# A change to a kernel

A Trainium2 kernel in raw Bass. Each change is traced through the code before it is run; then its result is given, and at the end why.

## The inputs

From the reference program:

~~~python
D_MODEL = 1024
BATCH = 1
SEQ = 128
DEPTH = 1
DEC_BATCH = 1
DEC_SEQ = 512
PAST_LEN = 128
GRID_W = 64
NA_HEADS = 8
NA_HEAD_DIM = 64
NA_WIDTH = NA_HEADS * NA_HEAD_DIM
NA_KH = 8
NA_KW = 16
NA_QB = 16
NA_KB = NA_QB + NA_KW
NA_SCALE = NA_HEAD_DIM ** -0.5
Q_BLOCK = 128
M_HEADS = 4
M_DK = 128
M_DV = 128
M_WIDTH = M_HEADS * M_DV
M_CHUNK = 128
M_SCALE = M_DK ** -0.5
M_F_BIAS_LO = 3.0
M_F_BIAS_HI = 6.0
CONV_WIDTH = 512
CONV_K = 3
D_FF = ((8 * D_MODEL // 3 + 255) // 256) * 256
N_BRANCH = 3
N_MOD = 6
EPS = 1e-6
NEG = -1e30
SPLITS = ([NA_WIDTH] * 3
          + [M_HEADS * M_DK, M_HEADS * M_DK, M_WIDTH, M_WIDTH, 2 * M_HEADS, 2 * M_HEADS]
          + [CONV_WIDTH] * 3
          + [N_BRANCH * D_MODEL])
D_IN = sum(SPLITS)
SPLIT_IDX = np.cumsum(SPLITS)[:-1].tolist()
kernel_name = 'hybrid_na_mlstm_conv_diffusion_step'
~~~

The reference program's inputs, by name, type and shape:

~~~text
x_prompt: float32 [1, 128, 1024]
x_sample: float32 [1, 512, 1024]
c: float32 [1, 1024]
cache_k: float32 [1, 1, 8, 128, 64]
cache_v: float32 [1, 1, 8, 128, 64]
state_C: float32 [1, 1, 2, 4, 128, 128]
state_n: float32 [1, 1, 2, 4, 128]
state_m: float32 [1, 1, 2, 4]
c_ctx: float32 [1024]
w_ada: float32 [1, 1024, 6144]
b_ada: float32 [1, 6144]
g_pre_mix: float32 [1, 1024]
g_post_mix: float32 [1, 1024]
g_pre_ffn: float32 [1, 1024]
g_post_ffn: float32 [1, 1024]
w_in: float32 [1, 1024, 8208]
b_gate: float32 [1, 3072]
m_b_i: float32 [1, 2, 4]
m_b_f: float32 [1, 2, 4]
na_rpb: float32 [1, 8, 15, 31]
m_norm_g: float32 [1, 512]
conv_w: float32 [1, 3, 512]
w_br_na: float32 [1, 512, 1024]
w_br_m: float32 [1, 512, 1024]
w_br_cv: float32 [1, 512, 1024]
w_out: float32 [1, 1024, 1024]
w_ffn_gate: float32 [1, 1024, 2816]
w_ffn_up: float32 [1, 1024, 2816]
w_ffn_down: float32 [1, 2816, 1024]
~~~

## The kernel

This version passes the check below. Parts that the changes do not touch are left out, as marked.

~~~python
import concourse.bass as bass
from concourse import mybir
from contextlib import ExitStack
F32 = mybir.dt.float32
F32R = mybir.dt.float32r
ALU = mybir.AluOpType
ACT = mybir.ActivationFunctionType
X = mybir.AxisListType.X
P = 128
D = 1024
KD = D // P
CTX, LAT = 128, 512
T = LAT + CTX
HT = T // 2
TT = T // P
EPS = 1e-6
HEADS, DH = 8, 64
GRID, ROWS = 64, LAT // 64
QB, KB, KW = 16, 32, 16
# ... lines 20 to 29 left out
UW = 256
BIG = 1e30
ROOM = 212832
# ... lines 33 to 35 left out
C_CB, C_CC, C_CX, C_GATE = 3600, 4112, 4624, 5136
R_BADA, R_GPM, R_GPF, R_BG, R_MG, R_CW, R_C, R_GPO = 0, 48, 56, 64, 88, 92, 104, 120
NROWS = 136
DOWN_TILES = [2] + [4] * ((FK - 2) // 4)
DOWN_FIRST = [sum(DOWN_TILES[:i]) for i in range(len(DOWN_TILES))]
ADA_AHEAD, ADA_PER_GATE = 2, {2: (0, 0, 0, 0), 0: (1, 4, 4, 4), 1: (4, 4, 1, 0)}
# ... lines 42 to 49 stand in the diff
    for kind in ("mq", "mk"):
        for p in range(2):
            u.append((kind, p, KD, UW))
    u.append(("mv", 0, KD, 512))
    u.append(("mif", 0, KD, P))
    for p in range(2):
        u += [("cc", p, KD, UW), ("cx", p, KD, UW), ("cb", p, KD, UW)]
    late = [("ada", (m, j), KD, P) for m in (2, 4, 3) for j in range(KD)]
    for b in (2, 0, 1):
        if b == 0:
            u += [("mo", 0, KD, UW), ("mo", 1, KD, UW)] + [late.pop(0) for _ in range(ADA_AHEAD)]
        for i in range(4):
            u.append(("gate", (b, i), KD, UW))
            u.append(("br", (b, i), 4, UW))
            u += [late.pop(0) for _ in range(ADA_PER_GATE[b][i])]
    for c in range(2):
        u.append(("out", (c,), KD, 512))
    u += [("fg", 0, KD, UW), ("fu", 0, KD, UW)]
# ... lines 68 to 71 left out
UNITS = weight_units()
# ... lines 73 to 76 left out
FIRST_ADA = 8
def parts_of(n):
    kind, _, kc, w = UNITS[n]
# ... lines 80 to 82 left out
BLOCKS = [(n, p) for n in range(len(UNITS)) for p in range(parts_of(n))]
BLOCK_OF = {np_: b for b, np_ in enumerate(BLOCKS)}
def block_shape(b):
    kind, _, kc, w = UNITS[BLOCKS[b][0]]
# ... lines 87 to 91 left out
UNIT_OF = {(k, w): n for n, (k, w, _, _) in enumerate(UNITS)}
NA_UNITS = ([("lat", hp, j) for hp in (0, 1) for j in range(NQB)] + [("ctx", 0, 0)]
            + [("lat", hp, j) for hp in (2, 3) for j in range(NQB)] + [("ctx", 1, 0)])
ML_UNITS = []
# ... lines 96 to 107 left out
def make_plan():
    plan, groups = [], []
    def group(kind, unit, *what, bank=None):
        g = len(groups)
        groups.append(dict(kind=kind, unit=unit, what=what, eng=drain_engine(kind, what),
                           bank=g % 4 if bank is None else bank))
        plan.append(("group", g))
        return g
# ... lines 116 to 121 left out
    def use(n, *parts):
# ... lines 123 to 125 left out
    def split_to(end):
        while ahead[0] < min(end, len(BLOCKS)):
            b = ahead[0]
            ahead[0] += 1
            plan.append(("split", b))
            if is_ada(b) and UNITS[BLOCKS[b][0]][1][1] == KD - 1:
                plan.append(("ada_fin", UNITS[BLOCKS[b][0]][1][0]))
    held = []
    side = []
    def unit(n):
        kind, which = UNITS[n][:2]
        for j, emit in enumerate(tiles(n)):
            later = 0
            if kind == "gate" and which[0] != 2:
                g0 = BLOCK_OF[n, 0]
                adas = ADA_PER_GATE[which[0]][which[1]]
                split_to(g0 + 3 + [adas // 2, (3 * adas + 3) // 4, adas, adas + (which != (1, 3))][j])
                if j % 2 == 0:
                    plan.append(("use", g0 + j // 2))
            elif kind == "br" and which[0] != 2 and which != (1, 3) and j == 0:
                split_to(BLOCK_OF[n, 0] + 3 + ADA_PER_GATE[which[0]][which[1]])
                plan.append(("use", BLOCK_OF[n, 0]))
            elif UNITS[n][:2] == ("br", (1, 3)):
                if j == 0:
                    plan.append(("use", BLOCK_OF[n, 0]))
                if j < 2:
                    plan.append(("out_split", j, j + 1))
                else:
                    split_to(BLOCK_OF[n, 0] + j)
            elif j % 2 == 0 and j // 2 < parts_of(n):
                plan.append(("use", BLOCK_OF[n, j // 2]))
                later = BLOCK_OF[n, j // 2] + BLOCKS_HELD
                if kind not in ("cb", "cc", "cx", "gate", "br"):
                    split_to(later)
# ... lines 160 to 163 left out
            if UNITS[n][:2] == ("cc", 0) and j == 0:
                plan.append(("mstat",))
            if UNITS[n][:2] == ("cc", 0) and j == 2:
# ... lines 167 to 173 stand in the diff
            if held:
                plan.append(held.pop())
            if side and j == 1 and UNITS[n][0] in ("q", "k", "mq", "mk"):
                plan.append(("half", len(groups)))
                plan.extend(side.pop(0))
            split_to(later)
            if UNITS[n][:2] == ("cx", 0) and j == 0:
                plan.append(("mexp",))
            emit()
            x = groups[-1]
# ... lines 184 to 219 stand in the diff
    plan.append(("kc",))
    plan.append(("bias0",))
    plan.append(("vout",))
    n = FIRST_ADA + 1
    while UNITS[n][0] != "out":
        kind, which = UNITS[n][0], UNITS[n][1]
        if kind != "ada":
            if kind == "mif":
                for s in side:
                    plan.extend(s)
                side = []
                group("kout", n)
                plan.append(("na_end",))
            elif kind == "mv":
                for t in range(TT):
                    for j in range(4):
# ... lines 236 to 242 stand in the diff
                        else:
                            group("mv", n, t)
                        if t == TT - 1:
                            split_to(BLOCK_OF[n, j] + BLOCKS_HELD + 1)
# ... lines 247 to 249 left out
                plan.append(("out_split", 2, 4))
            if UNITS[n][:2] == ("br", (0, 3)):
                plan.append(("ada_rows", 2))
# ... lines 253 to 262 stand in the diff
            assert not side
            for c in range(TT):
                side.append([("hm", 0, c)])
        if kind == "mo" and which == 1:
            for c in range(TT + 2):
                side.append([("hm", 1, c)] * (c < TT) + [("hm", 2, c - 2)] * (c >= 2))
        n += 1
    plan.append(("out_start",))
    for j in range(4):
        use(UNIT_OF[("out", (0,))], j)
        for t in range(TT):
            if j == 3:
                group("out", UNIT_OF[("out", (0,))], 0, t, bank=(4, 1, 2, 3, 0)[t])
# ... lines 276 to 281 left out
    for t in range(3):
        for stage, lag in (("resid", 4), ("square2", 5), ("scale2", 6), ("turn2", 9), ("split2", 10)):
            slots.setdefault(4 * t + lag, []).append((stage, t))
    m = UNIT_OF[("out", (1,))]
    ff0 = BLOCK_OF[UNIT_OF[("fg", 0)], 0]
    split_to(BLOCK_OF[m, 3] + 1)
    for t in range(TT):
        for j in range(4):
            if t == 0:
                plan.append(("use", BLOCK_OF[m, j]))
# ... lines 292 to 299 stand in the diff
            plan += slots.pop(4 * t + j, [])
            if 4 * t + j == 9:
# ... lines 302 to 314 stand in the diff
    plan += [("tsum",), ("tsplit", 0)]
    ff_group("fg", 0, 0, 1)
    plan += [("tsplit", 1), ("wsum", 0)]
    ff_group("fg", 0, 1, 1)
    plan += [("wop", 0, 0), ("wop", 0, 1), ("tsplit", 2)]
    ff_group("fu", 0, 0, 1)
    plan += [("wop", 0, 2), ("wop", 0, 3)]
    ff_group("fu", 0, 1, 1)
    plan += [("tsplit", 3), ("wop", 0, 4), ("wop", 0, 5)]
    d0 = BLOCK_OF[UNIT_OF[("down", (0, 0))], 0]
    for w in range(WU):
        for q in range(7):
# ... lines 327 to 335 left out
            if w == WU - 1:
                if q == 1:
                    plan += [("down_start", piece) for piece in FIRST_DOWN[0]]
                    split_to(d0 + 1)
# ... lines 340 to 366 left out
def drains(eng, g):
    return sum(1 for x in GROUPS[:g + 1] if x["eng"] == eng)
# ... lines 369 to 378 left out
    if UNITS[n][0] in ("mv", "out") and p < 3:
# ... lines 380 to 385 left out
    kind, which = UNITS[n][:2]
# ... lines 387 to 401 left out
def place(kind, which, part):
# ... lines 403 to 416 left out
    return "w_in", 0, dict(q=C_NAQ, k=C_NAK, mq=C_MQ, mk=C_MK, mo=C_MO, cc=C_CC, cx=C_CX,
                           cb=C_CB)[kind] + which * UW + part * P
# ... lines 419 to 422 left out
def ada_slot(n):
    return n % 2
# ... lines 425 to 428 left out
def gid(kind, which, *what):
    return LAST[(kind, which, what)]
def program(nc, a, out, vline, gline, xline):
    ctx = ExitStack()
    with ctx:
# ... lines 434 to 454 left out
        (cst, cols, mod, half_bg, cond, small, gcol, adarow, gbias, neghalf, selr), R1 = chain(
            R0, ("cst", [P, 640], F32), ("cols", [P, NROWS], F32), ("mod", [P, 4, KD, 2], F32),
            ("half_bg", [P, 24], F32), ("cond", [P, KD, 32], F32),
            ("small", [P, 64], F32), ("gcol", [P, 2, 2, KD], F32), ("adarow", [P, 2, UW], F32), ("gbias", [RW, 3], F32),
            ("neghalf", [P, 8], F32), ("selr", [P, RW], F32R))
        ident = cst[:, 0:128]
        sel = cst[:, 128:130]
# ... lines 462 to 470 left out
        (mq, mk, mv, att), _ = chain(
            MQ, ("mq", [P, MH, T], F32), ("mk", [P, MH, T], F32), ("mv", [P, TT, MH, 129], F32),
            ("att", [P, 4, T], F32))
# ... lines 474 to 477 left out
        ada0 = at("ada0", [P, FIRST_ADA, KD * UW], ROOM - FIRST_ADA * KD * UW * 4)
# ... lines 479 to 485 left out
        MG = _e - 5120 - 20480
        cu = at("cu", [P, 2, T], MG)
        t1 = at("t1", [P, 2, T], MG + 5120)
# ... lines 489 to 514 left out
        ps = ctx.enter_context(nc.psum_tensor("ps", [P, 8, 512], F32))
# ... lines 516 to 522 left out
        ada_in = [sem(f"ada_in{i}") for i in range(FIRST_ADA)]
# ... lines 524 to 531 left out
        gemm_done, part_done, first_done, act_drain, dve_drain = sems("gemm_done part_done first_done act_drain dve_drain")
# ... lines 533 to 536 left out
        mod_in, h_aff, h_hid, h_lod = sems("mod_in h_aff h_hid h_lod")
# ... lines 538 to 590 left out
        def wait_release(eng, b):
            kind, value = RELEASE[b]
            eng.wait_ge(dict(gemm=gemm_done, part=part_done, first=first_done)[kind], value)
# ... lines 594 to 616 left out
        def _(sp):
            sp.dma_start(cols[:, :], a["cols"]).then_inc(cols_in, 16)
            def load(b):
                if D0 <= b < D0 + BLOCKS_HELD:
                    sp.wait_ge(flo_done, 7 * (WU - 2 + (b - D0) // 2) + 7)
                elif b >= BLOCKS_HELD and is_ada(b - BLOCKS_HELD):
                    sp.wait_ge(ada_done, adas_done(b - BLOCKS_HELD))
                elif b >= BLOCKS_HELD:
                    wait_lo(sp, b - BLOCKS_HELD)
                sp.dma_start(raw[:, b % BLOCKS_HELD, :], source(b)).then_inc(raw_in[b % BLOCKS_HELD], 16)
# ... lines 627 to 634 left out
                src = a["x_sample"][0, tok(t), :] if t < CH else a["x_prompt"][0]
                sp.dma_start(xb[:, t % 2, :], src).then_inc(xb_in[t % 2], 16)
            for t in range(TT):
                src = a["x_sample"][0, tok(t), :] if t < CH else a["x_prompt"][0]
# ... lines 639 to 648 stand in the diff
            for step in PLAN:
                if step[0] == "split":
                    if W0 <= step[1] < D0:
                        wait_lo(sp, step[1])
                        load_wide(*divmod(step[1] - W0, 2))
                    elif step[1] + BLOCKS_HELD < len(BLOCKS):
                        load(step[1] + BLOCKS_HELD)
                elif step[0] == "wu" and step[2] == 0:
                    w = step[1]
                    sp.wait_ge(flo_done, 7 * w + 7)
                    for f in range(2):
                        if w + 2 < WU:
                            load_wide(w + 2, f)
                        else:
                            load(D0 + 2 * (w + 2 - WU) + f)
# ... lines 664 to 669 left out
                elif step[0] == "na_end":
                    g = gid("kout", 0)
                    sp.wait_ge(dve_drain, drains("V", g))
                    sp.dma_start(out["k"][0, 0].rearrange("h s d -> s h d"),
                                 sx[:, 0, :, :].rearrange("p a k -> p (a k)")[:, 0:512].rearrange(
                                     "p (h d) -> p h d", h=HEADS)).then_inc(stored, 16)
# ... lines 676 to 682 stand in the diff
                    _, dr, hp, _, _ = ML_UNITS[n]
                    sp.wait_ge(ml_c, n + 1)
                    sp.dma_start(out["C"][0, 0, dr, 2 * hp:2 * hp + 2].rearrange("h d e -> d h e"),
# ... lines 686 to 688 left out
                elif step[0] == "ada_store":
                    q = (2, 5).index(step[1])
                    sp.wait_ge(gl_row, q + 1)
                    sp.dma_start(bass.AP(gline.tensor, q * 2 * D, [[P, 2 * KD], [1, P]]),
                                 adarow[0:2 * KD, 0, 0:P]).then_inc(gl_out, 16)
                elif step[0] == "ada_rows":
# ... lines 695 to 698 left out
                    else:
                        sp.wait_ge(hm_tr, TT)
                        sp.wait_ge(gemm_done, gid("fg", 0, 0, 1) + 1)
                        for s in c_out:
                            sp.wait_ge(s, 64)
                    src = bass.AP(gline.tensor, q * 2 * D, [[0, P], [D, 2], [1, D]])
# ... lines 705 to 721 left out
                elif step[0] == "final":
                    t = step[1]
                    if t == TT - 1:
# ... lines 725 to 727 left out
                        sp.dma_start(out["yp"][0, :, 512:D], x1[:, t, 512:D]).then_inc(stored, 16)
# ... lines 729 to 741 left out
        def _(pool):
# ... lines 743 to 753 left out
            for t in range(TT):
                pool.wait_ge(x_sq, t + 1)
                rstd(small[:, 8 + t:9 + t], small[:, t:t + 1], 1, D).then_inc(x_rstd, 1)
            def bias(hp):
# ... lines 758 to 761 left out
                first = [0, 4, 9, 13][hp]
                for y, free in ((0, 1), (1, 3), (2, 4)):
# ... lines 764 to 766 left out
                    for i in range(2):
                        ins = nc.gpsimd.tensor_tensor(
                            bm[:, y, i, 0:256].rearrange("p (r k) -> p r k", r=ROWS),
                            braw[:, i, :].rearrange("p (r k) -> p r k", r=ROWS)[:, :, sh:sh + KB],
                            mask_na[:, y, :].unsqueeze(1).to_broadcast([P, ROWS, KB]), ALU.add)
                    ins.then_inc(bias_rd, 1)
            pool.wait_ge(const2_in, 16)
            for step in PLAN:
# ... lines 775 to 781 stand in the diff
                    bias(0)
                    pool.wait_ge(bias_rd, 3)
                    load_bias(pool, br_in, 1)
                elif step[0] == "vout":
                    for t in range(CH):
                        pool.wait_ge(act_drain, drains("A", gid("v", 0, t)))
# ... lines 788 to 804 left out
                elif step == ("use", BLOCK_OF[UNIT_OF[("mo", 0)], 0]):
# ... lines 806 to 808 left out
                elif step[0] == "group" and GROUPS[step[1]]["kind"] == "mo":
                    x = GROUPS[step[1]]
                    f, h = x["what"]
                    pool.wait_ge(act_drain, drains("A", step[1]))
                    v = mo[:, 2 * UNITS[x["unit"]][1] + f, half(h)]
                    nc.gpsimd.tensor_scalar(v, v, 0.5, 0.5, ALU.mult, ALU.add).then_inc(mo_rd, 1)
# ... lines 815 to 827 left out
                elif step[0] == "square2":
# ... lines 829 to 831 left out
                    rstd(v, v, 1, D).then_inc(x1_rstd, 1)
# ... lines 833 to 841 left out
        def _(act):
# ... lines 843 to 858 left out
            def branch_hi(src, last_group, ready, k0):
                act.wait_ge(gemm_done, last_group + 1)
# ... lines 861 to 863 left out
            def first_ff_hi(t):
                act.wait_ge(fp_done, 7 * (WU - 1) + (1 if t in FIRST_DOWN[0] else 4))
                act.wait_ge(dve_drain, drains("V", gid("fu", 0, 1, 1)))
# ... lines 867 to 879 left out
            def drain(g):
# ... lines 881 to 886 left out
                if kind == "q":
                    f, h = x["what"]
                    act.wait_ge(gemm_done, g + 1)
# ... lines 890 to 898 left out
                elif kind == "v":
                    t, = x["what"]
                    act.wait_ge(gemm_done, g + 1)
                    dst = vst[:, t, :] if t < CH else vtok[:, 8, :]
                    nc.scalar.activation(dst, ps[:, x["bank"], :], ACT.Copy).then_inc(act_drain, 1)
                elif kind in ("mq", "k", "mk"):
                    dst, sc = dict(mq=(mq, M_SCALE), k=(nak, 1.0), mk=(mk, 1.0))[kind]
                    f, h = x["what"]
                    act.wait_ge(gemm_done, g + 1)
                    nc.scalar.activation(dst[:, 2 * which + f, half(h)], bank, ACT.Copy, scale=sc).then_inc(act_drain, 1)
                elif kind == "mif":
                    f, h = x["what"]
                    act.wait_ge(gemm_done, g + 1)
                    nc.scalar.activation(mifc[:, h, :], bank, ACT.Copy).then_inc(act_drain, 1)
                elif kind == "mv":
                    t, = x["what"]
                    act.wait_ge(gemm_done, g + 1)
                    nc.scalar.activation(mv[:, t, :, 0:128], ps[:, x["bank"], :].rearrange("p (h d) -> p h d", h=MH),
                                         ACT.Copy).then_inc(act_drain, 1)
                elif kind == "cc":
                    f, h = x["what"]
                    act.wait_ge(gemm_done, g + 1)
                    act.wait_ge(conv_rd, 2 * which)
                    nc.scalar.activation(cu[:, f, half(h)], bank, ACT.Copy).then_inc(act_drain, 1)
                elif kind == "cb":
                    f, h = x["what"]
                    if h == 1:
                        act.wait_ge(dve_drain, drains("V", g))
                        act.wait_ge(ms_rd, 3)
                        nc.scalar.activation(bo_hi[:, 2 * which + f, :], t1[:, f, :], ACT.Copy).then_inc(bo_hid, 1)
                elif kind == "gate":
                    f, h = x["what"]
                    b, i = which
                    act.wait_ge(gemm_done, g + 1)
# ... lines 933 to 938 left out
                elif kind == "mo":
                    f, h = x["what"]
                    act.wait_ge(gemm_done, g + 1)
                    act.wait_ge(ml_h, len(ML_UNITS))
                    nc.scalar.activation(mo[:, 2 * which + f, half(h)], bank, ACT.Tanh, scale=0.5).then_inc(act_drain, 1)
                elif kind == "ada_row":
                    act.wait_ge(gemm_done, g + 1)
                    nc.scalar.activation(adarow[:, ada_slot(n), :], ps[:, x["bank"], 0:UW],
                                         ACT.Copy).then_inc(act_drain, 1)
                elif kind == "fg":
                    f, h = x["what"]
                    act.wait_ge(gemm_done, g + 1)
                    nc.scalar.activation(sg[:, 2 * f + h, :], bank, ACT.Silu).then_inc(act_drain, 1)
                elif kind in ("out", "down"):
                    c, t = x["what"]
                    full = ps[:, x["bank"], :]
                    act.wait_ge(gemm_done, g + 1)
# ... lines 956 to 979 left out
            def silu(w, i):
                act.wait_ge(*((fz, w + 1), (fm, w + 1), (fy, w + 1), (fp_done, 7 * w + 7))[i])
                v = sg[:, (0, 3, 1, 2)[i], :]
                if i == 3:
                    if w:
                        act.wait_ge(fff, 4 * (w // 2))
                    else:
                        act.wait_ge(dve_drain, drains("V", gid("fu", 0, 1, 1)))
# ... lines 988 to 1024 left out
            for step in PLAN:
# ... lines 1026 to 1056 left out
                elif step[0] == "na":
                    _, sub, s = step
# ... lines 1059 to 1092 left out
                elif step[0] == "ml":
                    _, sub, n = step
                    ch, dr, hp, first, last = ML_UNITS[n]
# ... lines 1096 to 1114 left out
                elif step[0] == "out_split":
                    _, k0, k1 = step
                    act.wait_ge(merged_add, 4 * (8 + (k1 + 1) // 2))
                    act.wait_ge(gemm_done, gid("gate", (1, 3), 1, 1) + 1)
                    for k in range(k0, k1):
                        nc.scalar.activation(h_hi[:, k, :], merged[:, k, :], ACT.Copy, scale=0.5).then_inc(mg_hid, 1)
                elif step[0] == "tsplit":
# ... lines 1122 to 1125 left out
                    if j == 3:
                        act.wait_ge(gemm_done, gid("fu", 0, 1, 1) + 1)
# ... lines 1128 to 1131 left out
                elif step[0] == "ada_turn":
# ... lines 1133 to 1136 left out
                    nc.scalar.activation(adarow[0:2 * KD, 0, 0:P], ps[0:2 * KD, 7, 0:P], ACT.Copy).then_inc(gl_row, 1)
# ... lines 1138 to 1172 left out
        def _(dve):
# ... lines 1174 to 1223 left out
            def drain(g):
# ... lines 1225 to 1229 left out
                full = ps[:, x["bank"], :]
                bank = full[:, 0:HT]
                if kind in ("out", "down"):
# ... lines 1233 to 1239 left out
                    nc.vector.tensor_tensor(dst, full, gd[:, cnd, cc], ALU.mult).then_inc(dve_drain, 1)
                    return
                dve.wait_ge(gemm_done, g + 1)
                if kind == "kout":
                    nc.vector.tensor_copy(sx[:, 0, :, :].rearrange("p a k -> p (a k)")[:, 0:512], full).then_inc(dve_drain, 1)
                elif kind == "mifs":
# ... lines 1246 to 1248 left out
                    nc.vector.tensor_scalar(lf[:, half(h)], bank[64:64 + RW], gbias[:, 1:2], None,
                                            ALU.add).then_inc(dve_drain, 1)
                elif kind == "cx":
                    f, h = x["what"]
                    dve.wait_ge(act_drain, drains("A", gid("cc", which, f, h)))
                    v = cu[:, f, half(h)]
                    nc.vector.tensor_tensor(v, bank, v, ALU.mult).then_inc(dve_drain, 1)
                elif kind == "cb":
                    f, h = x["what"]
                    dve.wait_ge(conv_rd, 2 * which + f + 1)
                    v = t1[:, f, half(h)]
                    nc.vector.tensor_tensor(v, bank, v, ALU.mult).then_inc(dve_drain, 1)
                    if h == 1:
                        k = 2 * which + f
                        dve.wait_ge(bo_hid, k + 1)
                        nc.vector.tensor_tensor(bo_lo[:, k, :], t1[:, f, :], bo_hi[:, k, :].bitcast(F32),
                                                ALU.subtract).then_inc(bo_lod, 1)
                elif kind == "br":
                    f, h = x["what"]
                    b, i = which
                    dve.wait_ge(act_drain, drains("A", gid("gate", which, f, h)))
                    v = gt[:, f, half(h)]
                    mg = merged[:, 2 * i + f, half(h)]
                    nc.vector.scalar_tensor_tensor(v, v, 1.0, bank, ALU.add, ALU.mult).then_inc(dve_drain, 1)
                    dve.wait_ge(dve_drain, drains("V", g))
                    if b == 2:
                        nc.vector.tensor_copy(mg, v).then_inc(merged_add, 1)
# ... lines 1276 to 1290 stand in the diff
                    dve.wait_ge(act_drain, drains("A", gid("fg", which, f, h)))
                    nc.vector.tensor_tensor(ff[:, 2 * which + f, half(h)], bank, sg[:, 2 * f + h, :], ALU.mult).then_inc(dve_drain, 1)
            def operand_lo(w, q):
# ... lines 1294 to 1297 left out
            def weight_sums(w):
# ... lines 1299 to 1303 left out
                nc.vector.tensor_tensor(s1, a21, a22, ALU.add).then_inc(fs_done, 1)
# ... lines 1305 to 1309 left out
            def collect(w, i):
# ... lines 1311 to 1325 left out
                if gate:
                    if u:
                        dve.wait_ge(fff, 4 * u)
                    else:
                        dve.wait_ge(dve_drain, drains("V", gid("fu", 0, 1, 1)))
                    nc.vector.tensor_tensor(s, y, x, ALU.add).then_inc(done, 1)
                else:
                    nc.vector.tensor_tensor(x, y, x, ALU.add).then_inc(done, 1)
# ... lines 1334 to 1386 left out
            for step in PLAN:
# ... lines 1388 to 1399 left out
                elif step[0] == "xturn":
# ... lines 1401 to 1409 left out
                elif step[0] == "use":
# ... lines 1411 to 1415 left out
                elif step[0] == "group":
                    drain(step[1])
                elif step[0] == "h":
                    k = step[1]
# ... lines 1420 to 1427 stand in the diff
                    ins.then_inc(h_aff, 1)
                elif step[0] == "hsplit":
                    k = step[1]
# ... lines 1431 to 1433 left out
                elif step[0] == "na":
                    _, sub, s = step
                    if sub == 0:
# ... lines 1437 to 1448 left out
                        if s < len(NA_UNITS):
# ... lines 1450 to 1456 left out
                            if kind == "lat":
# ... lines 1458 to 1460 left out
                                nc.vector.tensor_tensor(sx[:, b], ps[:, 4:6, 0:NKEY], bm[:, BTYPE[j]],
                                                        ALU.add).then_inc(na_add, 1)
# ... lines 1463 to 1482 left out
                elif step[0] == "conv":
                    _, which, f = step
                    dve.wait_ge(dve_drain, drains("V", gid("cx", which, f, 1)))
# ... lines 1486 to 1500 left out
                elif step[0] == "mstat":
                    dve.wait_ge(dve_drain, drains("V", gid("kout", 0)))
# ... lines 1503 to 1558 left out
                elif step[0] == "ml":
                    _, sub, n = step
                    ch, dr, hp, first, last = ML_UNITS[n]
# ... lines 1562 to 1610 left out
                elif step[0] == "hm":
                    _, sub, c = step
                    v = small[:, 16 + 4 * c:20 + 4 * c] if c < 4 else small[:, 32:36]
                    if sub == 0:
                        sq = st_sb[:, :, :, :].rearrange("p a b c -> p (a b c)")
                        link(nc.vector.tensor_tensor(sq, hsum[:, c, :], hsum[:, c, :], ALU.mult))
                        nc.vector.tensor_reduce(v, sq.rearrange("p (h d) -> p h d", h=MH), X, ALU.add).then_inc(hm_sq, 1)
                        dve.wait_ge(hm_sq, c + 1)
                    elif sub == 1:
                        dve.wait_ge(hm_rstd, c + 1)
                        y = hsum[:, c, :].rearrange("p (h d) -> p h d", h=MH)
                        nc.vector.tensor_tensor(y, y, v.unsqueeze(2).to_broadcast([P, MH, 128]), ALU.mult).then_inc(hm_nrm, 1)
# ... lines 1623 to 1636 left out
                elif step[0] == "tsum":
# ... lines 1638 to 1643 left out
                    nc.vector.tensor_tensor(b11, b22, b11, ALU.add).then_inc(ts_done, 1)
# ... lines 1645 to 1667 left out
                elif step[0] == "resid":
                    t = step[1]
                    dve.wait_ge(y_rstd, t + 1)
                    dve.wait_ge(dve_drain, drains("V", gid("out", (1,), 1, t)))
                    dve.wait_ge(xb_in[t % 2], 16 * (t // 2 + 1))
                    nc.vector.scalar_tensor_tensor(x1[:, t, :], x1[:, t, :], small[:, t:t + 1], xb[:, t % 2, :],
                                                   ALU.mult, ALU.add).then_inc(x1_rd, 1)
# ... lines 1675 to 1690 left out
                elif step[0] == "final":
# ... lines 1692 to 1694 left out
                    dve.wait_ge(dve_drain, drains("V", gid("down", (1, 5), 1, t)))
# ... lines 1696 to 1700 left out
                    nc.vector.scalar_tensor_tensor(x1[:, t, 512:D], yb[:, t % 2, :], r, x1[:, t, 512:D],
                                                   ALU.mult, ALU.add).then_inc(fin_rd, 1)
                    dve.wait_ge(fin_rd, t + 1)
        @block.tensor
        def _(pe):
            def bank_free(g):
                prev = last_user(GROUPS[g]["bank"], g)
                if prev is not None:
                    e = GROUPS[prev]["eng"]
                    pe.wait_ge(act_drain if e == "A" else dve_drain, drains(e, prev))
# ... lines 1711 to 1714 left out
            def wide_product(w, q):
                bank = (0, 2, 0, 1, 0, 1, 0)[q]
                first = q in (0, 1, 3)
# ... lines 1718 to 1720 left out
                if w < 2 and q == 0:
                    pe.wait_ge(act_drain, drains("A", gid("fg", 0, 1, 1)))
                    if w:
                        pe.wait_ge(dve_drain, drains("V", gid("fu", 0, 1, 1)))
# ... lines 1725 to 1733 left out
                for k in range(4):
                    ins = three(wbank(w, bank), hi[:, k], lo[:, k], xh[:, k], xl[:, k],
                                first and k == 0, k == 3, not first)
# ... lines 1737 to 1740 left out
            def group(g, half_only=False):
# ... lines 1742 to 1744 left out
                full = ps[:, x["bank"], :]
                if kind not in ("out", "down", "mv") and (half_only or ("half", g) not in PLAN):
                    bank_free(g)
                if kind == "ada_row":
                    pe.wait_ge(ada_in[n], 16)
                    for o in range(2):
                        for q in range(4):
                            k = 4 * o + q
                            w = ada0[:, n, k * UW:(k + 1) * UW]
                            ins = nc.tensor.matmul(full[32 * q:32 * q + 32, 0:UW], cond[:, k, :], w,
# ... lines 1755 to 1768 stand in the diff
                    pe.wait_ge(h_aff, KD)
                    for o in range(2):
                        for q in range(4):
                            ins = nc.tensor.matmul(full[32 * q:32 * q + 32, 0:HT], wm[:, 4 * o + q, :],
                                                   xnt[:, 4 * o + q, half(h)], start=(o == 0), stop=(o == 1))
                elif kind == "mifs":
                    f, h = what
                    pe.wait_ge(act_drain, drains("A", gid("mif", 0, 0, h)))
                    pe.wait_ge(const2_in, 16)
                    ins = nc.tensor.matmul(full[:, 0:HT], selm, mifc[:, h, :], start=True, stop=True)
                elif kind == "kout":
                    for i in range(4):
                        ins = nc.tensor.transpose(full[:, i * P:(i + 1) * P], nak[:, i, LAT:T], ident)
                elif kind in ("out", "down"):
                    part(kind, what[0], what[1], 3 if kind == "out" else 5).then_inc(gemm_done, 1)
                    return
                elif kind == "mv":
                    mv_part(what[0], 3).then_inc(gemm_done, 1)
                    return
                else:
                    f, h = what
                    halved = ("half", g) in PLAN
                    first, last = (0, 4) if half_only else (4, KD) if halved else (0, UNITS[n][2])
                    for k in range(first, last):
                        if kind in ("fg", "fu") and which == 0 and k % 4 == 0:
# ... lines 1794 to 1797 left out
                        else:
                            xh, xl = h_hi, h_lo
                        ins = three(full[:, 0:HT], weight(w_hi, n, k, f), weight(w_lo, n, k, f), xh[:, k, half(h)], xl[:, k, half(h)],
# ... lines 1801 to 1807 stand in the diff
                n = FIRST_ADA
# ... lines 1809 to 1820 stand in the diff
                g = gid("mv", 0, t)
                if j == 0:
                    bank_free(g)
# ... lines 1824 to 1827 left out
            def part(kind, c, t, i):
                n = UNIT_OF[(kind, (c,) if kind == "out" else (c, i))]
                g = gid(kind, (c,) if kind == "out" else (c, 5), c, t)
# ... lines 1831 to 1860 left out
            for step in PLAN:
                if step[0] == "wu":
                    wide_product(step[1], step[2])
                elif step[0] == "xturn":
# ... lines 1865 to 1872 left out
                            ins = nc.tensor.transpose(turned_x(t, hh)[:, kk, :],
                                                      xt[:, t, tok(4 * hh + kk)], ident)
                        ins.then_inc(x_tr, 1)
# ... lines 1876 to 1882 stand in the diff
                    if GROUPS[step[1]]["unit"] != FIRST_ADA:
                        group(step[1])
                elif step[0] == "part":
                    (mv_part(*step[3:]) if step[1] == "mv" else part(*step[1:])).then_inc(part_done, 1)
                elif step[0] == "na":
                    _, sub, s = step
                    if sub == 0:
                        n = s - 2
                        if 0 <= n < len(NA_UNITS):
                            kind, hp, j = NA_UNITS[n]
                            pe.wait_ge(na_pt, n + 1)
                            if n == 0:
                                pe.wait_ge(vc_in, 16)
                                pe.wait_ge(v_in, 16 * 2 * NQB)
                                pe.wait_ge(act_drain, drains("A", gid("v", 0, CH)))
# ... lines 1898 to 1912 left out
                        if s < len(NA_UNITS):
                            kind, hp, j = NA_UNITS[s]
                            p = (hp if kind == "lat" else 2 * hp) // 2
                            pe.wait_ge(act_drain, drains("A", gid("k", p, 1, 1)))
# ... lines 1917 to 1963 left out
                elif step[0] == "ml":
                    _, sub, n = step
                    ch, dr, hp, first, last = ML_UNITS[n]
# ... lines 1967 to 1982 left out
                    else:
                        pe.wait_ge(ml_st, n + 1)
                        pe.wait_ge(ml_kw, n + 1)
                        if n == 0:
                            pe.wait_ge(mv_ones, 1)
                            pe.wait_ge(act_drain, drains("A", gid("mv", 0, TT - 1)))
# ... lines 1989 to 2007 left out
                elif step[0] == "ada_turn":
# ... lines 2009 to 2012 left out
                    else:
                        pe.wait_ge(dve_drain, drains("V", gid("fu", 0, 1, 1)))
# ... lines 2015 to 2050 left out
_PLAIN = ["x_prompt", "x_sample"]
_OUTS = dict(yp=(1, CTX, D), ys=(1, LAT, D), k=(1, 1, HEADS, CTX, DH), v=(1, 1, HEADS, CTX, DH),
             C=(1, 1, 2, MH, DK, 128), n=(1, 1, 2, MH, DK), m=(1, 1, 2, MH))
def kernel(**inputs):
    import numpy as np
    import concourse.bacc as bacc
    from concourse.bass_utils import run_bass_kernel_spmd
    x = {n: np.ascontiguousarray(v) for n, v in inputs.items()}
    given = {n: x[n] for n in _PLAIN}
    given["consts"] = constants()
    blocks = np.zeros((len(STORED), P, 1024), np.float32)
    shapes = {origin(b): block_shape(b) for b in range(len(BLOCKS))}
    for (name, k0, c0), i in STORED_AT.items():
        kc, w = shapes.get((name, k0, c0), (KD, P))
        dst = blocks[i].reshape(P, kc, w)
        if name == "w_ada":
            blocks[i] = x[name][0, :, c0:c0 + P].T
        else:
            src = x[name][0, k0 * P:(k0 + kc) * P, c0:c0 + w].reshape(kc, P, w)
            dst[:] = src.transpose(1, 0, 2)
# ... lines 2071 to 2079 stand in the diff
        "g_pre_mix", "g_pre_ffn", "b_gate", "m_norm_g", "conv_w", "c", "c_ctx", "g_post_mix", "g_post_ffn")]).T)
    given["cond_rows"] = np.stack([x["c"][0], x["c_ctx"]])
    rpb = np.zeros((HEADS, 16 * 64), x["na_rpb"].dtype)
    rpb.reshape(HEADS, 16, 64)[:, 0:15, 16:47] = x["na_rpb"][0]
    first = (7 - np.arange(ROWS))[:, None] * 64 + np.arange(QB)[None, :]
    span = first.reshape(P, 1) + np.arange(512)[None, :]
    given["rpb"] = np.ascontiguousarray(rpb[:, span].reshape(4, 2, P, 512).transpose(0, 2, 1, 3))
    given["cache_k"] = np.ascontiguousarray(
        x["cache_k"][0, 0].reshape(4, 2, CTX, DH).transpose(1, 3, 0, 2).reshape(P, 4, CTX))
    given["cache_v"] = np.ascontiguousarray(x["cache_v"][0, 0].transpose(1, 0, 2).reshape(CTX, HEADS * DH))
    state = np.zeros((P, 8, 129), np.float32)
    state[:, :, 0:128] = x["state_C"][0, 0].reshape(8, DK, 128).transpose(1, 0, 2)
    state[:, :, 128] = x["state_n"][0, 0].reshape(8, DK).T
    given["state"] = state
    gb = np.zeros((RW, 3), x["m_b_i"].dtype)
# ... lines 2095 to 2098 left out
    given["gbias"] = gb
    nc = bacc.Bacc("TRN2", target_bir_lowering=False, num_devices=1)
    a = {n: nc.dram_tensor("in_" + n, v.shape, F32, kind="ExternalInput").ap() for n, v in given.items()}
    vline = nc.dram_tensor("vline", (LAT, 512), F32).ap()
    gline = nc.dram_tensor("gline", (2, 2, D), F32).ap()
# ... lines 2104 to 2108 left out
~~~

## The check

Each version is built for the chip and then run in the instruction-level simulator with its race detector on. The run must end, and the outputs must be finite and agree with the reference within bounds. A version can fail by a data race, a semaphore race, a deadlock, NaN or inf, wrong values, a read of memory that it has not written, or a refusal by the build. The simulator fills memory that was never written with NaN and refuses most reads of bytes that still belong to an earlier tile.

## Change 1, to the kernel above

~~~diff
--- before.py
+++ after.py
@@ -42,8 +42,8 @@
 def weight_units():
     u = []
     ada = lambda which, i: ("ada", (which, i), KD, UW)
-    for i in range(4):
-        u += [ada(1, i), ada(0, i)]
+    for k in range(KD):
+        u.append(ada("first", k))
     u.append(("v", 0, KD, 512))
     for p in range(2):
         u += [("q", p, KD, UW), ("k", p, KD, UW)]
@@ -167,7 +167,7 @@
                 plan.append(("mscan",))
             if UNITS[n][:2] == ("cx", 0) and j == 0:
                 plan.append(("mnat",))
-            if UNITS[n][:2] == ("cb", 0) and j == 0:
+            if UNITS[n][:2] == ("cx", 0) and j == 3:
                 plan.append(("mcols",))
             if side and (kind != "br" or j % 2 == 0 or UNITS[n][:2] == ("br", (2, 3))):
                 plan.extend(side.pop(0))
@@ -184,36 +184,39 @@
             if x["kind"] == "cx" and x["what"][1] == 1:
                 held.append(("conv", UNITS[n][1], x["what"][0]))
     for step, t in (("xsq", 0), ("xsq", 1), ("xturn", 0), ("xsq", 2), ("xsq", 3), ("xturn", 1), ("xsq", 4),
-                    ("xturn", 2), ("xturn", 3), ("xturn", 4)):
+                    ("xturn", 2), ("xturn", 3)):
         plan.append((step, t))
-    def first_rows(i):
-        group("ada_row", 2 * i, bank=4)
-        group("ada_row", 2 * i + 1, bank=5)
-    def first_cols(i):
-        group("ada_pair", 2 * i + 1, bank=6)
+    def rows(k):
+        group("ada_row", k, bank=4 + k % 2)
+    def columns(k):
+        group("ada_pair", k, bank=6)
     mif = UNIT_OF[("mif", 0)]
-    first_rows(0)
-    first_cols(0)
-    plan.append(("h", 0))
+    rows(0)
+    columns(0)
+    plan += [("xturn", 4), ("h", 0)]
     split_to(1)
-    plan += [("hsplit", 0), ("h", 1), ("hsplit", 1), ("first", 0)]
-    first_rows(1)
-    split_to(2)
-    first_cols(1)
-    plan += [("h", 2), ("h", 3), ("hsplit", 2), ("hsplit", 3), ("first", 1)]
-    for i in (2, 3):
-        first_rows(i)
-        split_to(i + 1)
-        plan.append(("first", 2 * i - 2))
-        first_cols(i)
-        plan += [("h", 2 * i), ("h", 2 * i + 1), ("hsplit", 2 * i), ("hsplit", 2 * i + 1), ("first", 2 * i - 1)]
-    group("mif", mif, 0, 0, bank=4)
-    group("mif", mif, 0, 1, bank=5)
-    split_to(6)
-    plan.append(("first", 6))
+    plan.append(("hsplit", 0))
+    rows(1)
+    columns(1)
+    plan += [("h", 1), ("hsplit", 1)]
+    for k in range(KD):
+        plan.append(("first", k, 0, 2))
+        if k + 2 < KD:
+            rows(k + 2)
+        plan.append(("first", k, 2, TT))
+        if k + 2 < KD:
+            columns(k + 2)
+            if k % 2 == 0:
+                split_to(k // 2 + 2)
+            plan += [("h", k + 2), ("hsplit", k + 2)]
+        if k == 5:
+            split_to(5)
+        if k == 6:
+            group("mif", mif, 0, 0, bank=4)
+            group("mif", mif, 0, 1, bank=5)
+            split_to(6)
     group("mifs", mif, 0, 0, bank=6)
     group("mifs", mif, 0, 1, bank=4)
-    plan.append(("first", 7))
     split_to(7)
     for t in range(TT):
         group("v", FIRST_ADA, t, bank=t if t < 4 else 7)
@@ -236,7 +239,7 @@
                         if t == 0:
                             split_to(BLOCK_OF[n, 3] + 1)
                             plan.append(("use", BLOCK_OF[n, j]))
-                        if side and j % 2 == 0:
+                        if side and (j % 2 == 0 or t == TT - 1):
                             plan.extend(side.pop(0))
                         if j < 3:
                             plan.append(("part", "mv", 0, t, j))
@@ -253,10 +256,10 @@
         if kind == "k":
             if which == 0:
                 N = len(NA_UNITS)
+                side.append([])
                 for s in range(N + 2):
                     side += [[("na", 0, s)], [("na", 1, s)]]
         if kind == "cx" and which == 0:
-            side.append([])
             for s in range(len(ML_UNITS)):
                 side += [[("ml", 0, s)], [("ml", 1, s)]]
         if kind == "mo" and which == 0:
@@ -292,8 +295,6 @@
             if j == 3:
                 if t == TT - 1:
                     plan.append(("resid", 3))
-                    split_to(ff0 + 3)
-                    plan.append(("square2", 3))
                 group("out", m, 1, t, bank=(5, 6, 7, 4, 6)[t])
             else:
                 plan.append(("part", "out", 1, t, j))
@@ -302,13 +303,15 @@
                 split_to(ff0 + 1)
     def ff_group(k, i, f, h):
         group(k, UNIT_OF[(k, i)], f, h, bank=(4 if k == "fu" else 0) + 2 * h + f)
-    plan += [("scale2", 3), ("resid", 4), ("square2", 4), ("use", ff0)]
-    plan.append(("scale2", 4))
+    split_to(ff0 + 2)
+    plan += [("square2", 3), ("resid", 4)]
+    split_to(ff0 + 3)
+    plan += [("scale2", 3), ("square2", 4), ("use", ff0)]
+    ff_group("fg", 0, 0, 0)
     split_to(ff0 + 4)
-    ff_group("fg", 0, 0, 0)
     plan.append(("use", ff0 + 1))
     ff_group("fg", 0, 1, 0)
-    plan += [("turn2", 3), ("split2", 3), ("use", ff0 + 2)]
+    plan += [("turn2", 3), ("scale2", 4), ("split2", 3), ("use", ff0 + 2)]
     ff_group("fu", 0, 0, 0)
     plan += [("turn2", 4), ("split2", 4), ("use", ff0 + 3)]
     ff_group("fu", 0, 1, 0)
@@ -639,10 +642,10 @@
                 sp.dma_start(xt[:, t, :], src).then_inc(x_in[t], 16)
                 if t == 0:
                     sp.dma_start(cst[:, 0:160], a["consts"][:, 0:160]).then_inc(const_in, 16)
-            for i in range(4):
-                for j in (2 * i, 2 * i + 1):
-                    sp.dma_start(ada0[:, j, :], a["w_first"][j]).then_inc(ada_in[j], 16)
-                load(i)
+            for j in range(KD):
+                sp.dma_start(ada0[:, j, :], a["w_first"][j]).then_inc(ada_in[j], 16)
+                if j % 2 == 0:
+                    load(j // 2)
             sp.dma_start(cst[:, 160:640], a["consts"][:, 160:640]).then_inc(const2_in, 16)
             sp.dma_start(wm[:, :, :], a["w_mif"]).then_inc(wm_in, 16)
             sp.dma_start(kct[:, :, :], a["cache_k"]).then_inc(kc_in, 16)
@@ -676,7 +679,7 @@
                     sp.dma_start(out["v"][0, 0].rearrange("h s d -> s h d"),
                                  vtok[:, 8, :].rearrange("p (h d) -> p h d", h=HEADS)).then_inc(stored, 16)
                 elif step[0] == "kc":
-                    sp.wait_ge(gemm_done, gid("ada_row", (0, 3)) + 1)
+                    sp.wait_ge(gemm_done, gid("ada_row", ("first", KD - 1)) + 1)
                     load_bias(sp, br0_in, 0)
                 elif step[0] == "ml" and step[1] == 1 and ML_UNITS[step[2]][0] == CH:
                     n = step[2]
@@ -775,7 +778,7 @@
                 if step[0] == "bias0":
                     pool.wait_ge(h_lod, KD)
                     pool.wait_ge(gemm_done, gid("mifs", 0, 0, 1) + 1)
-                    pool.wait_ge(gemm_done, gid("ada_row", (0, 3)) + 1)
+                    pool.wait_ge(gemm_done, gid("ada_row", ("first", KD - 1)) + 1)
                     nc.gpsimd.memset(bm[:, :, :, 256:NKEY], 0.0).then_inc(bias_zero, 1)
                     nc.gpsimd.memset(mv[:, :, :, 128:129], 1.0).then_inc(mv_ones, 1)
                     pool.dma_start(vtok[:, 9, :], a["cache_v"]).then_inc(vc_in, 16)
@@ -1276,15 +1279,14 @@
                     else:
                         nc.vector.tensor_tensor(mg, mg, v, ALU.add).then_inc(merged_add, 1)
                 elif kind == "ada_pair":
-                    i = which[1]
-                    v = mod[:, 0:2, 2 * i:2 * i + 2, :]
-                    bc = cols[:, R_BADA:R_BADA + 16].rearrange("p (m k) -> p m k", m=2)[:, :, 2 * i:2 * i + 2]
-                    nc.vector.tensor_tensor(v, full[:, 0:8].rearrange("p (m k c) -> p m k c", m=2, k=2),
-                                            bc.unsqueeze(3).to_broadcast([P, 2, 2, 2]), ALU.add).then_inc(dve_drain, 1)
+                    k = which[1]
+                    v = mod[:, 0:2, k, :]
+                    bc = cols[:, R_BADA:R_BADA + 16].rearrange("p (m k) -> p m k", m=2)[:, :, k:k + 1]
+                    nc.vector.tensor_tensor(v, full[:, 0:4].rearrange("p (m c) -> p m c", m=2),
+                                            bc.to_broadcast([P, 2, 2]), ALU.add).then_inc(dve_drain, 1)
                     dve.wait_ge(dve_drain, drains("V", g))
-                    v = mod[:, 0, 2 * i:2 * i + 2, :]
-                    r = R_GPM + 2 * i
-                    nc.vector.scalar_tensor_tensor(v, v, 1.0, cols[:, r:r + 2].unsqueeze(2).to_broadcast([P, 2, 2]),
+                    v = mod[:, 0, k, :]
+                    nc.vector.scalar_tensor_tensor(v, v, 1.0, cols[:, R_GPM + k:R_GPM + k + 1].to_broadcast([P, 2]),
                                                    ALU.add, ALU.mult).then_inc(mod_in, 1)
                 elif kind == "fu":
                     f, h = x["what"]
@@ -1420,8 +1422,8 @@
                     if k < 4:
                         dve.wait_ge(xt_act, TT - 1)
                     dve.wait_ge(xt_dve, TT)
-                    dve.wait_ge(mod_in, k // 2 + 1)
-                    dve.wait_ge(dve_drain, drains("V", gid("ada_pair", (0, k // 2))))
+                    dve.wait_ge(mod_in, k + 1)
+                    dve.wait_ge(dve_drain, drains("V", gid("ada_pair", ("first", k))))
                     for c, sl in ((0, slice(0, LAT)), (1, slice(LAT, T))):
                         ins = nc.vector.tensor_scalar(xnt[:, k, sl], xnt[:, k, sl], mod[:, 0, k, c:c + 1],
                                                       mod[:, 1, k, c:c + 1], ALU.mult, ALU.add)
@@ -1755,14 +1757,12 @@
                                                    start=(o == 0), stop=(o == 1))
                 elif kind == "ada_pair":
                     pe.wait_ge(act_drain, drains("A", gid("ada_row", which)))
-                    if which == (0, 0):
+                    if which[1] == 0:
                         pe.wait_ge(xt_dve, 3)
                         pe.wait_ge(xt_act, 2)
                     for m in range(2):
-                        for k in range(2):
-                            o = 4 * m + 2 * k
-                            ins = nc.tensor.matmul(full[:, o:o + 2], adarow[:, m, k * P:(k + 1) * P], sel,
-                                                   start=True, stop=True)
+                        ins = nc.tensor.matmul(full[:, 2 * m:2 * m + 2], adarow[:, ada_slot(n), m * P:(m + 1) * P],
+                                               sel, start=True, stop=True)
                 elif kind == "mif":
                     f, h = what
                     pe.wait_ge(wm_in, 16)
@@ -1801,7 +1801,7 @@
                                     k == 0, k == UNITS[n][2] - 1)
                 if not half_only:
                     ins.then_inc(gemm_done, 1)
-            def first_unit(k):
+            def first_unit(k, t0, t1):
                 if k == 0:
                     pe.wait_ge(xt_dve, TT)
                     pe.wait_ge(xt_act, TT - 1)
@@ -1809,12 +1809,12 @@
                 if k % 2 == 0:
                     block_ready(BLOCK_OF[n, k // 2])
                 pe.wait_ge(h_lod, k + 1)
-                for t in range(TT):
+                for t in range(t0, t1):
                     ins = three(ps[:, t if t < 4 else 7, :], h_hi[:, k, tok(t)], h_lo[:, k, tok(t)],
                                 weight(w_hi, n, k), weight(w_lo, n, k), k == 0, k == KD - 1)
                     if k == KD - 1:
                         ins.then_inc(gemm_done, 1)
-                if k in (1, 3, 5):
+                if k in (1, 3, 5) and t1 == TT:
                     ins.then_inc(first_done, 1)
             def mv_part(t, j):
                 n = UNIT_OF[("mv", 0)]
@@ -1876,7 +1876,7 @@
                 elif step[0] == "use":
                     block_ready(step[1])
                 elif step[0] == "first":
-                    first_unit(step[1])
+                    first_unit(*step[1:])
                 elif step[0] == "half":
                     group(step[1], half_only=True)
                 elif step[0] == "group":
@@ -2071,9 +2071,8 @@
     given["w_blocks"] = blocks
     given["w_mif"] = np.zeros((P, KD, 32), np.float32)
     given["w_mif"][:, :, 0:16] = x["w_in"][0, :, C_MIF:C_MIF + 16].reshape(KD, P, 16).transpose(1, 0, 2)
-    given["w_first"] = np.stack([
-        x["w_ada"][0, :, m * D + i * UW:m * D + (i + 1) * UW].reshape(KD, P, UW).transpose(1, 0, 2).reshape(P, KD * UW)
-        for _, (m, i), _, _ in UNITS[:FIRST_ADA]])
+    given["w_first"] = np.ascontiguousarray(x["w_ada"][0, :, 0:2 * D].reshape(KD, P, 2, KD, P)[:, :, ::-1].transpose(
+        3, 1, 0, 2, 4).reshape(KD, P, KD * UW))
     b_ada = x["b_ada"].reshape(6, D)
     given["cols"] = np.ascontiguousarray(np.concatenate([b_ada[[1, 0, 2, 3, 4, 5]].reshape(-1, P)] + [
         x[n].reshape(-1, P) for n in (
~~~

### Trace

1. The diff in order.
 - `weight_units`: eight units `("first", k)` replace the four (1,i)/(0,i) pairs.
 - `mcols` moves from `cb 0` to `cx 0`, j=3.
 - Opening plan: `xturn 4` follows `columns(0)`; row groups use banks 4/5, pairs bank 6; `first` is split into t 0..1 and 2..4; the `mif`, `mifs` and split positions change.
 - `side` lists: the `mv` pop condition and the position of one empty entry.
 - FFN opening: `square2`, `resid`, `scale2`, `turn2` and the splits are reordered.
 - SP: the load loop for `ada0`/`raw`. SP and Pool: the gid name for the last `ada_row`.
 - DVE: `ada_pair` drain shapes, `mod_in` counts in `h`.
 - PE: pair matmuls, `first_unit(k, t0, t1)`, dispatch.
 - Host: `w_first`.

2. Does `w_first` match its readers? Rows 1024 x columns 2048 become (kc, p, m, k, c), m is reversed, and the transpose gives (k, p, kc, m, c). Each kc then holds 256 columns, the first 128 from chunk 1 and the next 128 from chunk 0. PE reads `ada0[:, n, k * UW:(k + 1) * UW]`, which fits. The pair writes `full[:, 0:2]` from columns 0:128 (chunk 1) and `full[:, 2:4]` from columns 128:256 (chunk 0). The bias is ordered `b_ada[[1, 0, ...]]`, so m=0 is the scale in all three places.

3. Are the DVE shapes legal? `mod[:, 0:2, k, :]` is [128,2,2], `full[:, 0:4]` becomes [128,2,2], and the bias [128,2,1] broadcasts to [128,2,2]. The second operation has `v` [128,2] against `cols[:, R_GPM + k:R_GPM + k + 1]` broadcast to [128,2]. A `dve_drain` wait sits between the two. One PSUM input, fp32, so both are legal.

4. Can ACT overwrite an `adarow` slot that a pair still reads? Row 2 writes slot 0, last read by pair 0. The ACT drain waits for `gemm_done` at row 2's group plus one. PE issued pair 0 before row 2, and the Trainium skill's TensorE page says matmuls complete in program order. Row 7 and pair 5 in slot 1 behave the same. Banks 4, 5 and 6 go through `bank_free`. Closed.

5. Can the moved `xturn 4` hit bank 4, 5 or 6? The passing code ran row 0 into bank 4, row 1 into bank 5, and pair 0 into bank 6 after `xt_dve` 3 only. A fifth turn living in those banks would have been overwritten before its own drain (`xt_dve` reaches 5), so it lives elsewhere. `h 0` still waits `xt_dve` TT, and `first 0` waits for both counters. The bank expression is left out, but this inference closes it.

6. Modulation counts: pair k gives `mod_in` k+1, and `h k` waits k+1. Plan order is columns(k), h k, hsplit k, then first k. At trip k=0 pair 2 precedes h 2; at k=5 pair 7 precedes h 7. No cycle.

7. Splits: block 0 is split before first 0. Trip 0 splits block 1, trip 2 block 2, trip 4 block 3, trip 5 block 4, trip 6 block 5. first 2, 4 and 6 use blocks 1, 2 and 3, each split before. `first_done` rises once for k in (1, 3, 5), only in the t1==TT half. Repeating `block_ready` in the second half adds only another call to a wait helper.

8. The last trip of the loop, k=7, appends `("first", 7, 0, 2)` and `("first", 7, 2, 5)`. Only afterwards does the plan take `group("mifs", mif, 0, 0, bank=6)` and `group("mifs", mif, 0, 1, bank=4)`, then the five `v` groups. In the old plan `("first", 7)` stood after both `mifs` groups. Does the counter `gemm_done` still match group numbers? `first_unit` increments it once per t when `k == KD - 1`, and `v` groups are skipped on PE by `if GROUPS[step[1]]["unit"] != FIRST_ADA`. Group numbers are assigned at `group()` calls. Rows 0..7 and pairs 0..7 take groups 0 to 15, in mixed order. `mif` takes 16 and 17, `mifs` takes 18 and 19, `v` takes 20 to 24.

9. PE increments in issue order: after `mif` 17 the counter is 18. first 7 with t=0 and 1 raises it to 19 and 20, and t=2, 3, 4 raise it to 21, 22, 23. Then `mifs` 18 raises it to 24 and `mifs` 19 to 25. The old order gave 19 and 20 to `mifs`, and 21 to 25 to the `v` products.

10. What does DVE wait for at `mifs` h=0? The printed line is `dve.wait_ge(gemm_done, g + 1)`, with g=18, so 19. The product for t=0 in bank 0 meets that. DVE then reads `bank[64:64 + RW]` of bank 6 over 320 columns, while the matmul `full[:, 0:HT], selm, mifc[:, h, :]` into bank 6 comes four token products later on PE. For h=1 the value 20 is met by t=1, and DVE reads bank 4 before its matmul.

11. Does another edge hold DVE back? DVE's preceding plan work is hsplit 7 and the splits of blocks 4 and 5. Their releases hang on `first_done` from k=1 and k=3, all before first 7. PE's own waits before `mifs` (`act_drain` of `mif`, `const2_in`, bank 6's earlier drain) order PE after others, and never DVE after this matmul. Lines 1246 to 1248 are left out, though the printed generic wait is likely the one gate on this group's matmul. PE's write and DVE's read of bank 6 are therefore unordered. The PSUM page of the Trainium skill says such an engine pair on one bank and quadrant can raise a collision.

12. Do the `v` drains suffer as well? Group 20 waits for 21, while t=0 was done at 19; group 24 waits for 25, while t=4 was done at 23. Those waits are late but safe. Later groups see the totals realigned at 25.

13. Remaining places, briefly. The FFN reorder keeps resid 4 before square2 4, before scale2 4, before turn2 4. The `mcols` and `side` moves shift steps whose waits are partly left out, and nothing printed breaks there. SP still loads raw blocks 0 to 3 and all eight `ada0` entries.

14. Weighing: the mismatch at `mifs` holds on every schedule, since the wait value 19 belongs to t=0 of first 7 and nothing else orders the bank 6 and bank 4 reads after their matmuls. All increments come from PE in a fixed order, so the forecast is an unordered PSUM access found by the race detector, with wrong gate values behind it.

Verdict before the run: it fails with a data race (chance of passing: 4 in 100).

### Result

The version read memory that it had not written, or went out of bounds.

~~~text
RuntimeError: Attempt to read data for sbuf tensor mifc_101 (id: 59) accessed memory that's potentially conflicting with
  - bm_69 (line 444, 
~~~

## Trying a fix

Step 9 found the miscount behind this. Pool's `bias0` waits for `gid("mifs", 0, 0, 1) + 1`, 20, reached at t=1 of first 7; its `bm` memset likely meets unread `mifc`. The message is cut after `bm_69`. Both `mifs` groups must precede first 7, mending the DVE waits too.

~~~diff
--- before.py
+++ after.py
@@ -216,6 +216,6 @@
             group("mif", mif, 0, 1, bank=5)
             split_to(6)
-    group("mifs", mif, 0, 0, bank=6)
-    group("mifs", mif, 0, 1, bank=4)
+            group("mifs", mif, 0, 0, bank=6)
+            group("mifs", mif, 0, 1, bank=4)
     split_to(7)
     for t in range(TT):
~~~

PE now raises `gemm_done` to 19 and 20 with the two `mifs` groups and to 21 through 25 with first 7, so Pool and DVE wait for the right matmuls. Bank 6 waits for pair 7 and bank 4 for `mif` 16, both drained earlier in the plan, so no cycle appears. The remaining risk is a second fault in the moved `mcols`, `side` or FFN steps, hidden by this early stop; their waits are partly left out. Chance of passing: 87 in 100.

The patched version passed the check.

The run confirms the order of `mifs` before first 7, with the moved `mcols`, `side` and FFN steps beside it; none was tested alone, and the patched version was not run on a chip. The patch cures the fault. The addresses of `mifc` and `bm` are in left-out lines; that they can share bytes rests on the message, which names both. The patch gives up first 7 as work between `mif` and `mifs`, where PE waits for ACT's drain. The cause's "must precede first 7" is too strong: the group numbers must follow the order of PE's increments, or the waits must be changed to match it.

## Why change 1 failed

A wait for `g + 1` covers group g only if that group's increment is among the first g + 1, which holds for every group only while the increments come in the order of the group numbers; the rule comes from the code. A wait that permits bytes to be reused depends on it as much as a wait for data.

In the kernel before the change, `("first", 7)` followed both `mifs` groups. Pool's wait was then for 16, which the last `mifs` matmul itself gave.

A chip would be exposed too (not run): Pool can overwrite operands, and DVE may read banks 6 and 4 before their matmuls.

The trace in hindsight. Steps 8 and 9 reached the root, and their counts 19 to 25 hold for the changed plan. The last sentence of step 9 is false: the old plan had only four pair groups, so it gave 15 and 16 to `mifs`, and 17 to 21 to the `v` products. Step 10 then followed only DVE's `dve.wait_ge(gemm_done, g + 1)`, and step 14 ranked that PSUM read first without listing the other waits on the same group numbers. Its forecast and the verdict therefore named the wrong failure: the run stopped at the read of `mifc`, not at a data race on PSUM. Step 10 also states the early reads as certain, while the waits only permit them. In step 5 the word "only" is false: the first pair also waits for `xt_act` 2.

No step visited Pool's `pool.wait_ge(gemm_done, gid("mifs", 0, 0, 1) + 1)`, printed in the diff as context just above the memset of `bm`, with only the `ada_row` wait between them. A wait for the last `mifs` matmul before Pool fills a buffer suggests that the buffer reuses bytes which that matmul reads. The trace's own value of 20 for t=1 comes three token products before the first `mifs` matmul, which points to memory taken over too early.

The early DVE read is a second consequence of the same miscount, not a separate fault. In the patched version DVE waits for 19 and 20, and the `mifs` matmuls give those values. The message does not report that read, and no run shows whether the detector would have flagged it.

To carry over. When a plan change moves counted increments past groups numbered at `group()`, recount the shared counter and check every engine's wait on the shifted numbers, above all waits that permit a buffer's bytes to be reused.
